# A change to a kernel

A Trainium2 kernel in Tile. Each change is traced through the code before it is run; then its result is given, and at the end why.

## The inputs

From the reference program:

~~~python
D_MODEL = 1024
BATCH = 1
SEQ = 512
DEPTH = 2
N_MEM = 256
HEAD_DIM = 64
ROPE_DIM = HEAD_DIM // 4
ROPE_THETA = 500000.0
RMS_EPS = 1e-6
N_TOK_HEADS = 12
N_MEM_HEADS = 4
MIX_WIDTH = (N_TOK_HEADS + N_MEM_HEADS) * HEAD_DIM
MEM_Q = N_MEM_HEADS * HEAD_DIM
D_FF = ((8 * D_MODEL // 3 + 255) // 256) * 256
Q_BLOCK = 128
DSA_KV_RANK = 128
DSA_NOPE = HEAD_DIM - ROPE_DIM
IDX_HEADS = 8
IDX_DIM = 64
DSA_TOPK_MAX = 256
DSA_COLS = [N_TOK_HEADS * HEAD_DIM, DSA_KV_RANK, ROPE_DIM,
            IDX_HEADS * IDX_DIM, IDX_DIM, IDX_HEADS, MEM_Q]
NSA_GROUPS = 2
NSA_HPG = N_TOK_HEADS // NSA_GROUPS
CMP_LEN = 32
CMP_STRIDE = 16
CMP_HIDDEN = 128
SLC_LEN = 64
SLC_TOP_MAX = 16
WIN = 512
NSA_Q_BLOCK = 64
FORCE_SCORE = 1e9
NSA_KV = NSA_GROUPS * HEAD_DIM
NSA_COLS = [N_TOK_HEADS * HEAD_DIM, NSA_KV, NSA_KV, NSA_KV, NSA_KV, NSA_KV, NSA_KV,
            N_TOK_HEADS * 3, MEM_Q]
N_A = (DEPTH + 1) // 2
N_B = DEPTH // 2
N_MIXERS = 2
N_GLA_LAYERS = (DEPTH + 1) // 2
def setup_inputs(seed=0):
    out = dict(first_inputs(seed))
    for name, value in second_inputs(seed + 1).items():
        if name != "x":
            out[name + "_2"] = value
    return out
def setup_inputs(seed=0):
    import zlib
    import numpy as np
    out = dict(_drawn_inputs(seed))
    spreads = {}
    factors = {'mem_norm': 8.0,
     'dsa_ckv_norm': 4.453,
     'nsa_cmp_pos_k': 64.0,
     'gla_b_gate_up_2': 8.0,
     'swa_sinks_2': 8.0,
     'ffn_norm': 3.913,
     'nsa_cmp_pos_v': 5.606,
     'nsa_cmp_k_w1': 4.038,
     'nsa_cmp_k_w2': 3.84}
    for name, (base, spread) in spreads.items():
        noise = np.random.default_rng([zlib.crc32(name.encode()), seed]).standard_normal(out[name].shape)
        drawn = base * np.exp(spread * noise) if base else spread * noise
        out[name] = __import__('jax').numpy.asarray(drawn.astype(out[name].dtype))
    for name, factor in factors.items():
        out[name] = (out[name] * factor).astype(out[name].dtype)
    return out
~~~

## The kernel

This version passes the check below. Parts that the changes do not touch are left out, as marked.

~~~python
import functools
from contextlib import ExitStack
import numpy as np
import concourse.bass as bass
import concourse.tile as tile
from concourse import mybir
from concourse._compat import with_exitstack
F32 = mybir.dt.float32
F32R = mybir.dt.float32r
AF = mybir.ActivationFunctionType
ALU = mybir.AluOpType
AX = mybir.AxisListType
P = 128
S = 512
D = 1024
KC = 8
# ... lines 17 to 33 left out
ALL = slice(0, S)
HALVES = (slice(0, 256), slice(256, 512))
G_ATTN, G_MEM, G_FFN, G_FIN, G_MIXPRE, G_MIXPOST, G_MLPPRE, G_MLPPOST = 0, 2, 4, 6, 7, 9, 11, 13
G_BOUT = 15
G_BIN = 16
def _consts():
# ... lines 40 to 46 left out
    ang = np.arange(S, dtype=np.float64)[:, None] * inv[None, :]
# ... lines 48 to 52 left out
    tok = np.arange(S).reshape(NB, P).T
# ... lines 54 to 61 left out
def run(fs):
    for f in fs:
        f()
# ... lines 65 to 70 left out
def mesh(a, b):
    out = []
    weave([functools.partial(out.append, f) for f in a], ([functools.partial(out.append, f) for f in b], 0, 1))
    return out
def weave(main, *fills):
    n, at = len(main), [0] * len(fills)
    for i, f in enumerate(main):
        f()
        for j, (fs, a, b) in enumerate(fills):
            while at[j] < len(fs) and (i + 1 - a * n) * len(fs) >= (at[j] + 1) * (b - a) * n:
                fs[at[j]]()
                at[j] += 1
    for j, (fs, a, b) in enumerate(fills):
        run(fs[at[j]:])
class Core:
# ... lines 86 to 95 left out
    def uid(self, s):
        self.n += 1
        return f"{s}_{self.n}"
    def blk(self, shape, dt, name):
        return self.bp.tile(list(shape), dt, tag="blk", name=self.uid(name))
    def pair(self, name):
        return self.blk([P, 2, S], F32R, name)
    def sm(self, shape, tag, bufs, dt=F32):
        return self.sp.tile(list(shape), dt, tag=tag, name=self.uid(tag), bufs=bufs)
    def lt(self, shape, tag, bufs, dt=F32):
        return self.lp.tile(list(shape), dt, tag=tag, name=self.uid(tag), bufs=bufs)
    def t2(self, shape=(P, S), dt=F32):
        return self.sm(shape, "t2", 3, dt)
    def t4(self, shape=(P, S), dt=F32):
        return self.sm(shape, "sm_s", 6, dt)
    def fd(self, shape=(P, S), dt=F32):
        return self.sm(shape, "fd", 2, dt)
    def t1(self, shape=(P, 256), dt=F32):
        return self.sm(shape, "t1", 4, dt)
    def psum(self, tag, dt=F32):
# ... lines 116 to 118 left out
        if tag == self.more:
            self.nm += 1
            if self.nm % (2 if tag == "acc" else 3) == 0:
                tag = "more"
        return self.pp.tile([P, 512], dt, tag=tag, name=self.uid(tag), bufs=1 if tag in ("acc", "more") else 2)
# ... lines 124 to 128 left out
    def acc(self):
        return self.psum("acc")
# ... lines 131 to 152 left out
    def sums(self, srcs, sl=ALL, scale=None):
        acc = self.sm([P, S], "rb", 2)
        if scale is None:
            for h in HALVES:
                if sl.start <= h.start and h.stop <= sl.stop:
                    self.sums_in(srcs(h), acc[:, h])
        else:
            for c, x in enumerate(srcs):
                o = self.t2() if c else acc
                self.A.activation(o[:, sl], x, AF.Square, scale=scale(c))
                if c:
                    self.V.tensor_tensor(acc[:, sl], acc[:, sl], o[:, sl], ALU.add)
        return self.sums_out(sl, acc)
    def sums_in(self, pairs, out, st=None, last=True):
        st = {} if st is None else st
        for x in pairs:
            o = self.t2([P, 2, 256])
            self.A.activation(o, x, AF.Square)
            if "a" in st:
                self.V.tensor_tensor(st["a"], st["a"], o, ALU.add)
            else:
                st["a"] = o
        if last:
            self.V.tensor_tensor(out, st["a"][:, 0], st["a"][:, 1], ALU.add)
    def sums_out(self, sl, acc):
        ps = self.gm()
        for b in range(sl.start // P, sl.stop // P):
            self.T.matmul(ps[:, b:b + 1], acc[:, b * P:(b + 1) * P], self.ones[:, 0:1], start=True, stop=True)
        return ps[:, sl.start // P:sl.stop // P]
    def rsqrt(self, v, n):
        s = self.sm([P, 16], "rs_s", 2)
        y = self.sm([P, 16], "rsq", 6)
        t = self.sm([P, 16], "rs_t", 2)
        self.A.activation(s[:, :n], v, AF.Sqrt)
        self.V.reciprocal(y[:, :n], s[:, :n])
        self.V.tensor_tensor(t[:, :n], y[:, :n], y[:, :n], ALU.mult)
        self.V.scalar_tensor_tensor(t[:, :n], t[:, :n], -0.5, v, ALU.mult, ALU.mult)
        self.V.scalar_tensor_tensor(y[:, :n], t[:, :n], 1.5, y[:, :n], ALU.add, ALU.mult)
        return y[:, :n]
    def meanv(self, ssum, n, dim, mul=None):
        v = self.sm([P, 16], "mv", 4)[:, :n]
        if mul is None:
            self.V.tensor_scalar(v, ssum, 1.0 / dim, EPS, ALU.mult, ALU.add)
        else:
            self.V.scalar_tensor_tensor(v, ssum, 1.0 / dim, mul, ALU.mult, ALU.mult)
            self.V.tensor_scalar(v, v, EPS, None, ALU.add)
        return v
    def rms(self, sl=ALL, srcs=None):
        srcs = srcs or self.xp
        n = (sl.stop - sl.start) // P
        return self.rsqrt(self.meanv(self.sums(srcs, sl), n, D), n)
    def xp(self, sl):
        return [self.x[:, c:c + 2, sl] for c in range(0, KC, 2)]
    def bcast(self, y, nb=NB, out=None):
        n = nb * P
        dg = self.t2()
        self.V.tensor_tensor(dg[:, :n].rearrange("p (b t) -> p b t", t=P),
                             self.ident[:, None, :].to_broadcast([P, nb, P]),
                             y[:, :, None].to_broadcast([P, nb, P]), ALU.mult)
        ps = self.gm()
        self.T.matmul(ps[:, :n], self.ones, dg[:, :n], start=True, stop=True)
        if out is None:
            out = self.sm([P, S], "rb", 2)[:, :n]
        self.A.activation(out, ps[:, :n], AF.Copy)
        return out
    def act_of(self, gain, sl=ALL, into=None):
        out = into or [self.pair("act") for _ in range(KC)]
        run(self.act_steps(gain, sl, out))
        return out
    def act_steps(self, gain, sl, out):
        return [lambda c=c: self.scaled(gain, sl, c, out[c][:, 0, sl], out[c][:, 1, sl]) for c in range(KC)]
    def act_half(self, gain, sl):
        ts = [self.blk([P, 2, 2, 256], F32R, "ah") for _ in range(4)]
        out = [(ts[c // 2][:, c % 2, 0], ts[c // 2][:, c % 2, 1]) for c in range(KC)]
        for c, o in enumerate(out):
            self.scaled(gain, sl, c, *o)
        return out
    def scaled(self, gain, sl, c, hi, lo):
        self.A.activation(hi, self.x[:, c, sl], AF.Copy, scale=gain(c))
        self.V.scalar_tensor_tensor(lo, self.x[:, c, sl], gain(c), hi.bitcast(F32), ALU.mult, ALU.subtract)
    def xs(self, sl=ALL):
        return [self.x[:, c, sl] for c in range(KC)]
    def gain(self, col, c):
        return self.gains[:, col * KC + c:col * KC + c + 1]
    def gainf(self, col):
        return lambda c: self.gain(col, c)
# ... lines 239 to 263 left out
    def tm_outer(self, act, ws, width):
        ps = [self.ps() for _ in range(NB)]
        for k in range(KC):
            for b, o in enumerate(ps):
# ... lines 268 to 270 left out
    def tr4(self, srcs, tag="gm"):
        ps = self.psum(tag, F32R)
        for j, x in enumerate(srcs):
# ... lines 274 to 297 left out
    def k_stack(self, src, out):
# ... lines 299 to 302 left out
        for i, st in enumerate((sh, sl)):
# ... lines 304 to 308 left out
    def rope(self, x, nh, eng=None, b0=0):
        e, nb = eng or self.G, x.shape[1]
        wide = lambda t, n: t[:, b0:b0 + nb, None, :].to_broadcast([P, nb, nh, n])
        t, u = (self.t1([P, nb, nh, 16]) for _ in range(2))
# ... lines 313 to 315 left out
        e.tensor_tensor(x[:, :, :, 0:16], t, u, ALU.add)
# ... lines 317 to 320 left out
    def softmax(self, sc, p, bias, m, z):
        self.V.tensor_tensor_reduce(p, sc, bias, -SCALE, 3.0e38, ALU.add, ALU.min, accum_out=m)
# ... lines 323 to 337 left out
        ps = self.psum("tr")
# ... lines 339 to 342 left out
    def causal_tasks(self, qk, half, biases, gate, done, last, engs):
        v = {}
        def task(blocks):
# ... lines 346 to 353 left out
            def softmax():
                w["p"] = self.t4()
                w["z"] = self.sm([P, 2], "sm_z", 6)
                m = self.sm([P, 2], "sm_m", 4)
                for i, (b, s) in enumerate(zip(blocks, cols)):
                    self.softmax(w["sc"][:, s], w["p"][:, s], biases[b], m[:, i:i + 1], w["z"][:, i:i + 1])
            def norm():
                r = self.sm([P, 2], "nm_r", 6)
                self.V.reciprocal(r[:, :nb], w["z"][:, :nb])
                for i, (b, s) in enumerate(zip(blocks, cols)):
# ... lines 364 to 393 left out
    def pv(self, acc, parts, start, stop):
        n = len(parts)
        def one(i, e):
            v, p, t0 = parts[i]
            return self.T.matmul(acc[e * 64:e * 64 + 64, t0:t0 + p[e].shape[-1]], v[e], p[e],
# ... lines 399 to 404 left out
    def causal_parts(self, half, vals, ps):
        if half == 0:
            return [((vals(c),) * 2, [p[:, s] for p in ps], c * P) for c, s in enumerate((slice(0, 256), slice(256, 384)))]
        return [((vals(c),) * 2, [p[:, c, t:] for p in ps], t) for c, t in enumerate((0, 0, 0, P))]
    def cat_pair(self, cat, j, pair, sl=ALL):
        self.split(pair, cat[j][:, 0, sl], cat[j][:, 1, sl])
    def mem_steps(self, layer, out):
# ... lines 412 to 415 left out
        def load(i):
            raw = self.wraw().rearrange("p (c t) -> p c t", c=4)
            hi, lo = (self.blk([P, 4, 256], F32R, "ma") for _ in range(2))
            self.nc.sync.dma_start(raw, self.a["memT"][:, 4 * i:4 * i + 4])
            if first:
                self.sums_in([raw[:, c:c + 2] for c in (0, 2)], sq[:, 0:256], st, i == 1)
            for c in range(4):
                g = self.gain(G_MEM + layer, 4 * i + c)
# ... lines 424 to 426 left out
        def stats():
            sl = slice(0, 256)
            r = self.rsqrt(self.meanv(self.sums_out(sl, sq), 2, D), 2)
            self.V.tensor_copy(self.mr, r)
            self.bcast(self.mr, 2, self.mrb)
        sq, st = first and self.sm([P, S], "rb", 2), {}
# ... lines 433 to 446 left out
        def values():
            pv = [self.gm(), self.gm()]
            for i in range(2):
                w = self.wunit(self.a["w_memv"][layer][:, i * 1024:(i + 1) * 1024], 1024, self.G)
                for c, ps in enumerate(pv):
# ... lines 452 to 457 left out
            for c, ps in enumerate(pv):
                self.A.activation(vt[:, c], ps[:, :256].rearrange("p (h d) -> p h d", h=4), AF.Copy,
                                  scale=self.mr[:, c:c + 1])
        return ([lambda i=i: load(i) for i in range(2)] + ([stats] if first else [])
                + [lambda u=u: keys(u) for u in range(2)] + [values])
    def mem_tasks(self, kv, cat, half):
        tasks = []
        for j in range(2):
            accs, buf = {}, {}
            tasks += [self.mem_task(kv, cat, j, half, i, accs, buf) for i in range(2)]
        return tasks
    def mem_task(self, kv, cat, j, half, i, accs, buf):
        w = {}
        b = 2 * half + i
        def s0():
            w["sc"] = sc = self.psum("ps")
            for e in range(2):
                kt = kv["k"][j]
                self.scores(cat[6 + j][:, e], b, (kt[:, 0, e], kt[:, 1, e]), 256, sc[:, e * 256:e * 256 + 256])
        def softmax():
            sc = w["sc"]
            m = self.sm([P, 2], "mm_m", 4)
            w["z"] = z = self.sm([P, 2], "mm_z", 6)
# ... lines 481 to 486 left out
        def norm():
            r = self.sm([P, 2], "nm_r", 6)
            self.V.reciprocal(r, w["z"])
            for e in range(2):
                self.normalize(w["p"][:, e * 256:e * 256 + 256], r[:, e:e + 1], None, "G")
        def trans():
            w["ps"] = self.transposes(w["p"], 512)
        def s2():
            if i == 0:
                buf["b"] = self.blk([P, 4, 256], F32, "pt")
            self.pt_copy(buf["b"][:, :, i * P:(i + 1) * P], w["ps"].rearrange("p (c t) -> p c t", t=P))
        def s3():
            if i == 0:
                return
            accs["a"] = acc = self.acc()
            self.pv(acc, [([kv["v"][0][:, c, 2 * j + e] for e in range(2)],
                           [buf["b"][:, 2 * e + c] for e in range(2)], 0) for c in range(2)], True, True)
        def s4():
            if i:
                self.pair_half(accs["a"], cat, 6 + j, half)
        return s0, softmax, norm, trans, s2, s3, s4
    def pair_half(self, acc, cat, j, half):
        self.cat_pair(cat, j, acc[:, 0:256], slice(half * 256, half * 256 + 256))
    def proj(self, cat, w, sl, evac, tag="any", eng=None):
        def step(u):
            wu, ps = self.wunit(w[u], eng=eng), self.psum(tag)[:, sl]
            self.gemm_fm(cat, [wu], [ps], sl)
            evac(u, ps)
        return [functools.partial(step, u) for u in range(KC)]
    def feed(self, nh, chunk, w_down, out):
        groups, hid = _groups(nh), {}
        def up(gi, act, sl=ALL, tag="any", eng=None):
            def step(i, j):
                t = hid.setdefault((gi, i), None) or self.pair("hid")
                hid[gi, i] = t
                chunk(j, t, act, sl, tag, eng)
            return [functools.partial(step, i, j) for i, j in enumerate(groups[gi])]
        def down(gi, sl=ALL):
            gk = len(groups[gi])
            nper = 8 // gk
            def step(u):
                w = self.wunit(w_down[groups[gi][0] + u])
                for i in range(nper):
                    ps = self.ps()[:, sl]
                    for k in range(gk):
                        s = slice((i * gk + k) * P, (i * gk + k + 1) * P)
                        self.mm3(ps, (w[0][:, s], w[1][:, s]), self.part(hid[gi, k], sl), k == 0, k == gk - 1)
                    out(u * nper + i, ps, sl, gi == 0)
            return [functools.partial(step, u) for u in range(KC // nper)]
        return up, down, len(groups) - 1
    def hidden(self, sl):
        return (self.t1(), self.t1()) if sl.stop - sl.start <= 256 else (self.t4(), self.t4())
    def glu(self, layer, cat):
        h0, h1 = HALVES
        gain = self.gainf(G_FFN + layer)
        w_in, w_o, v = self.a["w_ffn"][layer], self.a["w_o"][layer], {}
        def add(n, ps, sl):
            self.V.tensor_tensor(self.x[:, n, sl], ps, self.x[:, n, sl], ALU.add)
        def chunk(j, o, act, sl, tag, eng):
            ws = [self.wunit(w_in[u], eng=eng) for u in (j, FF1 + j)]
            if sl == ALL:
                outs = [self.psum(tag), self.psum(tag)]
            else:
                ps = self.psum(tag)
                outs = [ps[:, 0:256], ps[:, 256:512]]
            for w, ps in zip(ws, outs):
                self.gemm_fm(act, [w], [ps], sl)
            t, u = self.hidden(sl)
            self.V.tensor_tensor(t, outs[0], v["rb"][:, sl], ALU.mult)
            self.A.activation(t, t, AF.Silu)
            self.V.tensor_tensor(u, outs[1], v["rb"][:, sl], ALU.mult)
            self.G.tensor_tensor(u, u, t, ALU.mult)
            self.split(u, o[:, 0, sl], o[:, 1, sl], eng)
        up, down, last = self.feed(FF1, chunk, self.a["w_down"][layer], lambda n, ps, sl, first: add(n, ps, sl))
        def stats(sl):
            if sl == h0:
                v["rb"] = self.sm([P, S], "rb", 2)
            self.bcast(self.rms(sl), 2, v["rb"][:, sl])
        ah = []
        def first():
            ah.extend(self.act_half(gain, h0))
# ... lines 568 to 579 stand in the diff
                run(down(gi - 1))
            run(down(last))
        return fill, rest
    def post_steps(self, m, ss, gcol, sl, r2=None):
        nb = (sl.stop - sl.start) // P
        v = {}
        def stats():
            v["y"] = y = self.post_norm(ss(), sl, r2)
            for i, t in enumerate(m()):
                if i % 2:
                    self.V.tensor_scalar(t, t, y[:, i:i + 1], None, ALU.mult)
                else:
                    self.A.activation(t, t, AF.Copy, scale=y[:, i:i + 1])
        def group(i):
            ps = self.gm()
            n = nb * P
            for c in range(2):
                for j, t in enumerate(m()):
                    f = slice((2 * i + c) * P, (2 * i + c + 1) * P)
                    self.T.transpose(ps[:, c * n + j * P:c * n + (j + 1) * P], t[:, f], self.ident)
            for c in range(2):
                x = self.x[:, 2 * i + c, sl]
                self.V.scalar_tensor_tensor(x, ps[:, c * n:(c + 1) * n], self.gain(gcol, 2 * i + c), x, ALU.mult, ALU.add)
        return stats, group
    def post_norm(self, ss, sl, r2):
        nb = (sl.stop - sl.start) // P
        b = slice(sl.start // P, sl.stop // P)
        ssum = self.sm([P, 16], "pns", 2)[:, :nb]
        self.V.tensor_tensor(ssum, ss[:, b, 0], ss[:, b, 1], ALU.add)
        if r2 is None:
            return self.rsqrt(self.meanv(ssum, nb, D), nb)
        r4 = self.sm([P, 16], "pn4", 2)[:, :nb]
        self.V.tensor_tensor(r4, r2[:, b], r2[:, b], ALU.mult)
        y = self.rsqrt(self.meanv(ssum, nb, D, r4), nb)
        self.V.tensor_tensor(y, y, r2[:, b], ALU.mult)
        return y
    def square_sum(self, src, out):
        self.A.activation(self.t2(), src, AF.Square, accum_out=out)
    def tok_unit(self, w, parts, outs, blocks, start, stop):
        for b, ps in zip(blocks, outs):
            for j, x in enumerate(parts):
                self.mm3(ps, self.part(x, slice(b * P, (b + 1) * P)), [y[:, j * 512:(j + 1) * 512] for y in w],
                         start and j == 0, stop and j == len(parts) - 1)
    def mixer_out(self, layer, cat, w, bias, nxt, tag="any", eng=None):
        h0, h1 = HALVES
        gain = self.gainf(G_MLPPRE + layer)
        w_up, w_down, mt, v = self.a["w_up"][layer], self.a["w_down2"][layer], {}, {}
        blocks = lambda sl: range(sl.start // P, sl.stop // P)
        fs = lambda g: slice(g * 512, g * 512 + 512)
        def mix(sl, tag="any", eng=None):
            box = {}
            def step(u):
                g = u // 4
                if u == 0:
                    mt[sl.start] = [self.blk([P, D], F32, "m") for _ in blocks(sl)]
                if u % 4 == 0:
                    box["ps"] = [self.psum(tag) for _ in blocks(sl)]
                wu = self.wunit(w[u], eng=eng)
                self.tok_unit(wu, cat[2 * (u % 4):2 * (u % 4) + 2], box["ps"], blocks(sl), u % 4 == 0, u % 4 == 3)
                if u % 4 < 3:
                    return
                for b, m, ps in zip(blocks(sl), mt[sl.start], box["ps"]):
                    if bias is None:
                        self.square_sum(ps, v["ss"][:, b, g:g + 1])
                        self.A.activation(m[:, fs(g)], ps, AF.Copy)
                    else:
                        self.V.tensor_tensor(m[:, fs(g)], ps, v["bias"][:, fs(g)], ALU.add)
                        self.square_sum(m[:, fs(g)], v["ss"][:, b, g:g + 1])
            return [functools.partial(step, u) for u in range(KC)]
        def both(group, b):
            out = []
            for i in range(KC // 2):
                out += [functools.partial(group, i)] + b[i * 2:(i + 1) * 2]
            return out
        def post(sl):
            stats, group = self.post_steps(lambda: mt[sl.start], lambda: v["ss"], G_MIXPOST + layer, sl)
            return [stats] + both(group, self.act_steps(gain, sl, v["act"]))
        def chunk(j, o, act, sl, tag, eng):
            w, ps = self.wunit(w_up[j], eng=eng), self.psum(tag)[:, sl]
            self.gemm_fm(v["act"], [w], [ps], sl)
# ... lines 660 to 665 left out
        def up(gi, sl=ALL):
            def step(i):
                t = hid.setdefault((gi, i), None) or self.pair("hid")
                hid[gi, i] = t
                chunk(4 * gi + i, t, None, sl, "any", None)
            return [functools.partial(step, i) for i in range(4)]
        def down(gis, sl=ALL):
            box = {}
            def step(g, n):
# ... lines 675 to 677 left out
                if n == 0:
                    box["ps"] = [self.ps() for _ in blocks(sl)]
                tail = nxt is None and sl == h1 and g == 1 and n >= 2 * len(gis) - 2
# ... lines 681 to 683 left out
                for b, ps in zip(blocks(sl), box["ps"]):
# ... lines 685 to 692 left out
                    else:
                        self.V.tensor_tensor(o, ps, o, ALU.add)
                    if gi == last:
                        self.square_sum(o, v["fss"][:, b, g:g + 1])
                        if nxt is None:
                            self.V.scalar_tensor_tensor(o, o, v["r2"][:, b:b + 1], v["gain"][:, fs(g)],
# ... lines 699 to 702 left out
        def rows(name, i):
            t = self.blk([P, D], F32, name)
            self.nc.sync.dma_start(t, self.a["rows"][:, i])
            return t
        v["act"] = [self.pair("act") for _ in range(KC)]
        v["ss"], v["fss"] = (self.sm([P, NB, 2], t, 1) for t in ("mss", "fss"))
        if bias is not None:
            v["bias"] = rows("bias", bias)
        fill = mix(h0, tag, eng)
        def x_rows():
            v["xt"] = [self.blk([P, D], F32, "xt") for _ in range(NB)]
# ... lines 714 to 719 left out
        def result_of(bs):
            n, b = len(bs), slice(bs[0], bs[-1] + 1)
            va = self.sm([P, 16], "pns", 2)[:, :n]
            self.V.tensor_tensor(va, v["fss"][:, b, 0], v["fss"][:, b, 1], ALU.add)
            self.V.tensor_tensor(va, va, v["r4"][:, b], ALU.mult)
            self.V.tensor_scalar(va, va, EPS, None, ALU.add)
            y = self.rsqrt(va, n)
            for i, b in enumerate(bs):
                for g in range(2):
                    o = v["xt"][b][:, fs(g)]
                    self.V.scalar_tensor_tensor(o, v["f"][b][:, fs(g)], y[:, i:i + 1], o, ALU.mult, ALU.add)
                    self.nc.sync.dma_start(self.a["out"][b][:, fs(g)], o)
        def rest():
            weave(mix(h1), (post(h0), 0, 0.8))
            weave(up(0, h0) + up(1, h0), (post(h1), 0, 0.5))
            run(up(0, h1))
            run(up(1, h1))
            r = self.rms()
            r2 = self.sm([P, 16], "mlp_r2", 2)
            self.V.tensor_tensor(r2[:, :NB], r, r, ALU.mult)
            if nxt is None:
                v["r2"], v["r4"] = r2, self.sm([P, 16], "pn4", 2)
                self.V.scalar_tensor_tensor(v["r4"][:, :NB], r2[:, :NB], 1.0 / D, r2[:, :NB], ALU.mult, ALU.mult)
            f = v["f"] = [self.blk([P, D], F32, "f") for _ in range(NB)]
            run(down([0]))
            if nxt is None:
                v["gain"] = rows("gain", 1)
                weave(up(2), (x_rows(), 0, 1))
            for gi in range(2, last + 1):
                if nxt is not None or gi > 2:
                    run(up(gi))
                if gi < last:
                    run(down([gi - 1]))
            late = []
            for sl in HALVES:
                weave(down([last - 1, last], sl), (late, 0, 0.8))
                if nxt is None:
                    late = [lambda: result_of(list(blocks(h0)))] if sl == h0 else []
                else:
                    stats, group = self.post_steps(lambda sl=sl: [f[b] for b in blocks(sl)], lambda: v["fss"],
                                                   G_MLPPOST + layer, sl, r2)
                    late = [stats] + both(group, nxt(sl))
            return late
        return fill, rest
    def start(self, first=0):
# ... lines 765 to 767 left out
        self.x = self.cp.tile([P, KC, S], F32, name="x")
# ... lines 769 to 799 left out
    def layer0(self):
# ... lines 801 to 806 left out
        qx = [self.blk([P, NB, 256], F32, "qx") for _ in range(2)]
        for b in range(NB):
            self.evac_to(ms, 216, rstd)(b, p0[b])
        for g in range(2):
            run(self.tm_steps(act, w[1 + g], 256, self.evac_to(qx[g], 256, rstd), ("gm", "any", "gm", "gm"), b0=1))
        self.V.tensor_copy(self.identr, self.ident)
        qT, tqs, odd = [None] * KC, [None] * 4, {}
        qi = [self.pair("qi") for _ in range(4)]
        ki, kk, vv = self.pair("ki"), self.pair("kk"), self.lt([P, NB, 64], "vv", 1)
# ... lines 816 to 822 left out
        def logits(b, h):
# ... lines 824 to 832 left out
            elif h % 2:
                self.G.tensor_tensor(r[:, :n], r[:, :n], wh.to_broadcast([P, n]), ALU.mult)
                self.G.tensor_tensor(odd[b], odd[b], r[:, :n], ALU.add)
            else:
                self.V.scalar_tensor_tensor(biases[b], r[:, :n], wh, biases[b] if h else self.bias[b],
                                            ALU.mult, ALU.add)
            if h == 7:
                self.V.tensor_tensor(biases[b], biases[b], odd[b], ALU.add)
# ... lines 841 to 847 left out
        def shared():
# ... lines 849 to 854 left out
            r = self.rsqrt(self.meanv(ss[:, :4], 4, 128), 4)
# ... lines 856 to 875 left out
        def stacks(g):
# ... lines 877 to 879 left out
            def heads():
                dst.extend(self.pair("qT") for _ in range(2))
# ... lines 882 to 889 left out
            logs.append(self.stack_steps([(qx[g][:, b], b, qi[2 * g:2 * g + 2]) for g in range(2)], "ps")
                        + [part(logits, b, h) for h in range(8)])
# ... lines 892 to 894 left out
        run(q3[:2] + mem[:2])
        fill = q3[2:] + mesh(mem[2:], stacks(3)) + q_steps(0)
        run(logs[0])
        weave([part(top, 1, i) for i in range(16)], (logs[1] + logs[2] + [shared], 0, 1),
# ... lines 899 to 901 left out
        st = steps(mem + heads[0] + heads[1], self.OFFS)
        n0 = len(mem) + len(heads[0]) + self.OFFS[-1]
        fill, rest = self.glu(0, qT)
        weave(st[:n0], (mesh(q_steps(1), stacks(0)), 0, 0.27), (mesh(q_steps(2), stacks(1)), 0.27, 0.4),
              (stacks(2), 0.4, 0.55), ([part(top, b, i) for b in (2, 3) for i in range(16)], 0, 0.75))
        weave(st[n0:], (fill, 0, 1))
        rest()
    def dsa_tasks(self, j, qT, kk, vv, biases, half):
        ps, out = [], []
        def products(p):
            ps.append(p)
            if len(ps) == 2:
                self.accs[j, half] = acc = self.acc()
                self.pv(acc, self.causal_parts(half, lambda c: vv[:, c], ps), True, True)
# ... lines 916 to 919 left out
    def pair_last(self, cat, j, half):
        return lambda: self.pair_half(self.accs.pop((j, half)), cat, j, half)
    def layer1(self):
        self.more, self.evacs = "gm", "AAV"
        act = self.act_of(self.gainf(G_ATTN + 1))
        w1 = [self.blk([P, 8, P], F32, "w1") for _ in range(4)]
        for i, t in enumerate(w1):
# ... lines 927 to 930 left out
        pc = [self.ps() for _ in range(2)]
        self.gemm_fm(act, ws, pc)
        rstd = self.rms()
        rb = self.bcast(rstd)
        kcs = self.blk([P, 2, S], F32, "kcs")
        for i in range(2):
            self.V.tensor_tensor(kcs[:, i], pc[i], rb, ALU.mult)
        tk = [self.blk([P, NB, 256], F32, "tk") for _ in range(2)]
# ... lines 939 to 945 left out
        def gates():
            self.A.activation(gf, gf, AF.Exp, scale=-1.0)
            self.V.tensor_scalar(gf, gf, 1.0, None, ALU.add)
# ... lines 949 to 956 left out
        def keys(br):
            self.rope(tk[br][:, :, 0:128].rearrange("p b (g d) -> p b g d", d=64), 2)
            kT.append([self.pair("kT") for _ in range(2)])
# ... lines 960 to 962 left out
        def prep(g):
# ... lines 964 to 966 left out
            def heads():
                dst.extend(self.pair("qT") for _ in range(2))
# ... lines 969 to 985 left out
        weave(main, (self.compress(kcs, w1, w2, kcm, vcm) + [spread], 0, 0.3), ([lambda br=br: keys(br) for br in range(2)], 0.3, 0.5),
# ... lines 987 to 990 left out
        st = steps(mem + heads[0] + heads[1], self.OFFS)
        n0 = len(mem) + len(heads[0]) + self.OFFS[-1]
        fill, rest = self.glu(1, qT)
        weave(st[:n0], (prep(1), 0, 0.25), (prep(2), 0.25, 0.55))
        weave(st[n0:], (fill, 0, 1))
        rest()
    def compress(self, kcs, w1, w2, kcm, vcm):
        def step(i):
            kc4 = kcs[:, i].rearrange("p (n c t) -> p t n c", c=8, t=2)
            st = [self.t2([P, 2, 32, 8]) for ab in range(2)]
            for g in range(2):
                for par in range(2):
                    for ab in range(2):
                        pos = self.pos[g * 64:g * 64 + 64, i, par, ab * 8:ab * 8 + 8]
                        (self.G if ab else self.V).tensor_tensor(
                            st[ab][par * 64:par * 64 + 64, g], kc4[g * 64:g * 64 + 64, par],
                            pos[:, None, :].to_broadcast([64, 32, 8]), ALU.add)
# ... lines 1008 to 1013 left out
            t, u = (self.t1([P, 2, 32]) for _ in range(2))
# ... lines 1015 to 1017 left out
            self.V.tensor_scalar(t, t, 0.044715, 1.0, ALU.mult, ALU.add)
            self.V.tensor_tensor(t, t, y, ALU.mult)
            self.A.activation(t, t, AF.Tanh, scale=0.7978845608028654)
            self.V.tensor_scalar(t, t, 0.5, 0.5, ALU.mult, ALU.add)
# ... lines 1022 to 1038 left out
    def cmp_steps(self, g, tqs, kcm, gate, cTs):
# ... lines 1040 to 1046 left out
        def probs():
# ... lines 1048 to 1059 left out
            self.V.tensor_tensor(s, s, wide(self.cmpb), ALU.add)
# ... lines 1061 to 1064 left out
            self.V.tensor_reduce(m, s, AX.X, ALU.add)
# ... lines 1066 to 1069 left out
        def trans():
# ... lines 1071 to 1073 left out
            cTs[g] = cT = self.blk([P, S], F32, "cT")
            self.A.activation(cT, pt, AF.Copy)
        return [functools.partial(queries, i) for i in range(2)] + [probs], trans
    def nsa_tasks(self, j, qT, kT, vT, cTs, vz, gate, half):
        g, out = j // 3, []
        t = slice(half * 256, half * 256 + 256)
        def products(br, ps, p):
# ... lines 1081 to 1083 left out
            parts = self.causal_parts(half, lambda c: vT[br][:, c, g], ps)
            if br == 0:
                self.accs[j, half] = self.acc()
            else:
                parts.append(([vz[:, (2 * j + e) % 4, g] for e in range(2)], [cTs[j // 2][:, t]] * 2, 0))
            self.pv(self.accs[j, half], parts, br == 0, br == 1)
# ... lines 1090 to 1098 left out
    def layer2(self):
        self.more = "acc"
# ... lines 1101 to 1107 left out
        V.tensor_scalar(vv[:, 0:4], self.sums(self.xp), 1.0 / D, EPS, ALU.mult, ALU.add)
        s2 = self.sums(self.xs(), scale=self.gainf(G_FIN))
        e1 = self.sm([P, 16], "pn4", 2)[:, :4]
        V.tensor_scalar(e1, vv[:, 0:4], EPS, None, ALU.mult)
        V.scalar_tensor_tensor(vv[:, 4:8], s2, 1.0 / D, e1, ALU.mult, ALU.add)
        r = self.lt([P, 8], "r12", 1)
        V.tensor_copy(r, self.rsqrt(vv, 8))
        r1, r12 = r[:, 0:4], r[:, 4:8]
        rb = self.bcast(r12)
        rb1 = self.bcast(r1)
# ... lines 1118 to 1120 left out
        def v_evac(h):
            ts = [self.blk([P, 2, 2, 256], F32R, "v") for _ in range(2)]
# ... lines 1123 to 1133 left out
        pq, pk = self.acc(), self.acc()
# ... lines 1135 to 1145 left out
        la = [self.blk([P, 2, S], F32, "la") for _ in range(2)]
        ge = [self.blk([P, 2, S], F32, "ge") for _ in range(2)]
# ... lines 1148 to 1168 left out
        weave(gates, (v_steps(1), 0, 1))
        def final(c):
            t = self.t2()
            self.G.tensor_tensor(t, self.x[:, c], rb1, ALU.mult)
            self.A.activation(self.x[:, c], t, AF.Copy, scale=self.gain(G_FIN, c))
        finals = [functools.partial(final, c) for c in range(KC)]
        cat = []
        cur = self.gla_decay(0, la, rb)
        self.gla_qk(cur, pq, pk)
        prev = []
        for h in range(4):
            fill, nxt = [], {}
            if h < 3:
                fill = [lambda h=h: nxt.update(self.gla_decay(h + 1, la, rb))]
# ... lines 1183 to 1191 left out
            weave(prev + self.gla_steps(cur, vp.pop(h)), (fill, 0, 1))
            prev = [lambda cur=cur, h=h: cat.extend(self.gla_out(cur, sgs.pop(h), "gm" if h == 3 else "any"))]
            cur = nxt
        run(prev)
        def nxt(sl):
            self.act = self.act or [self.pair("act") for _ in range(KC)]
            return self.act_steps(self.gainf(G_MIXPRE + 1), sl, self.act)
        fill, rest = self.mixer_out(0, cat, self.a["w_glao"], None, nxt)
        run(fill)
        self.late = rest()
    def gla_decay(self, h, la, rb):
        V, st = self.V, {}
        st["dec"] = dec = self.lt([P, NB, 2], "dec", 2)
        st["db"] = db = self.lt([P, NB], "decb", 2)
        ps = self.ps()
# ... lines 1207 to 1209 left out
        st["e"], st["ki"], st["qd"] = (self.t4(), self.t4(),
                                       self.blk([P, S], F32, "qd"))
        e, ki = st["e"], st["ki"]
        self.A.activation(e, ps, AF.Exp)
        self.A.activation(ki, ps, AF.Exp, scale=-1.0)
        V.tensor_copy(dec, e[:, 63::64].rearrange("p (b c) -> p b c", c=2))
        V.tensor_tensor(db, dec[:, :, 0], dec[:, :, 1], ALU.mult)
        V.tensor_tensor(e, e, rb, ALU.mult)
        V.tensor_tensor(ki, ki, rb, ALU.mult)
# ... lines 1219 to 1227 left out
    def gla_steps(self, st, vs):
        V, kx, ki, qd, dec, db = self.V, st["e"], st["ki"], st["qd"], st["dec"], st["db"]
        at, ke, qs = self.pair("at"), self.pair("ke"), self.pair("qs")
# ... lines 1231 to 1258 left out
        def block(b):
            if b % 2 == 0:
                os.append(self.acc())
# ... lines 1262 to 1266 left out
            if b < NB - 1:
# ... lines 1268 to 1272 left out
                else:
                    V.scalar_tensor_tensor(sn, state[-1][0], db[:, b:b + 1], pd[:, :256], ALU.mult, ALU.add)
# ... lines 1275 to 1280 left out
    def gla_out(self, st, sg, tag):
        r = self.rsqrt(self.meanv(st["ss"][:, :4], 4, 256), 4)
        cat = [self.pair("cat") for _ in range(2)]
# ... lines 1284 to 1289 left out
        for c in range(2):
            self.split(pts[c], cat[c][:, 0], cat[c][:, 1])
        return cat
    def layer3(self):
# ... lines 1294 to 1296 left out
        rb = self.lt([P, S], "rb", 1)
        kh = [self.pair("kh") for _ in range(2)]
        vv = self.blk([P, NB, 2, 64], F32, "vv")
        qT = [None] * KC
        outs = [self.psum(t) for t in ("ps", "tr", "ps", "tr", "tr", "acc")]
        def unit(u, sl):
            self.gemm_fm(act, [self.wunit(w[u])], [outs[u][:, sl]], sl)
        stats = lambda sl: self.bcast(self.rms(sl), 2, rb[:, sl])
        late, self.late = self.late, []
        for sl in HALVES:
            weave([functools.partial(unit, u, sl) for u in range(6)], (late + [lambda sl=sl: stats(sl)], 0, 0.6))
            late = []
        bias = lambda u: self.gains[:, G_BIN * KC + u:G_BIN * KC + u + 1]
        def queries(j, ps):
            t = self.t2()
            self.V.tensor_tensor(t, ps, rb, ALU.mult)
            qT[j] = self.pair("qT")
            for e in range(2):
# ... lines 1315 to 1318 left out
                self.V.scalar_tensor_tensor(st[ro], t[r], bs, st[r].bitcast(F32), ALU.add, ALU.subtract)
# ... lines 1320 to 1331 left out
        run(q4[:-1])
        for u in range(2):
            t, f = self.t2(), self.t2()
            self.V.tensor_tensor(t, outs[u], rb, ALU.mult)
            self.V.tensor_scalar(f, t, bias(u), None, ALU.add)
# ... lines 1337 to 1353 left out
        st = steps([self.swa_task(j, 2 * half + i, qT, kh, vv, bufs, ns)
                    for half in range(2) for j in range(KC) for i in range(2)], self.OFFS)
        n0 = 2 * KC + self.OFFS[-1]
        fill, rest = self.mixer_out(1, qT, self.a["w_swao"], 0, None, "gm", self.G)
        weave(st[:n0], (q4[-1:] + [f for j in range(5, KC) for f in q_steps(j)], 0, 0.58))
        weave(st[n0:], (fill, 0, 1))
        run(rest())
    def swa_task(self, j, b, qT, kh, vv, bufs, ns):
# ... lines 1362 to 1369 left out
        def softmax():
            sc = w["sc"]
            w["z"] = z = self.sm([P, 2], "mm_z", 6)
            m = self.sm([P, 2], "mm_m", 4)
            w["p"] = p = self.t4()
            for e in range(2):
                h = 2 * j + e
                o = slice(e * 256, e * 256 + n)
                self.V.tensor_tensor_reduce(p[:, o], sc[:, o], self.swa[:, 256 - n:256], -SCALE, ns[:, h:h + 1],
                                            ALU.add, ALU.min, accum_out=m[:, e:e + 1])
                self.A.activation(p[:, o], p[:, o], AF.Exp, bias=m[:, e:e + 1], scale=-1.0, accum_out=z[:, e:e + 1])
            w["sk"] = sk = self.lt([P, 2], "sk", 4)
            self.G.tensor_tensor(sk, self.sinks[:, 2 * j:2 * j + 2], m, ALU.add)
            self.A.activation(sk, sk, AF.Exp)
        def norm():
            self.G.tensor_tensor(w["z"], w["z"], w["sk"], ALU.add)
            r = self.sm([P, 2], "nm_r", 6)
# ... lines 1387 to 1401 left out
        def s3():
# ... lines 1403 to 1405 left out
            self.accs[j, half] = acc = self.acc()
            self.pv(acc, [((vv[:, c, g],) * 2,
# ... lines 1408 to 1414 left out
def body(ctx, tc, a, layers=(0, 1, 2, 3), ffn=True):
# ... lines 1416 to 1420 left out
    run(k.late)
# ... lines 1422 to 1443 left out
def pack(i):
# ... lines 1445 to 1447 left out
    o["xT"] = np.ascontiguousarray(f("x")[0].T.reshape(KC, P, S).transpose(1, 0, 2))
# ... lines 1449 to 1457 left out
    for n, v in enumerate(gains):
# ... lines 1459 to 1467 left out
    for n, k in enumerate(("nsa_cmp_pos_k", "nsa_cmp_pos_v")):
# ... lines 1469 to 1472 left out
    o["w_dsa"] = _tm(np.concatenate([dsa[:, 1424:1488], dsa[:, 1488:1496], dsa[:, 768:896], dsa[:, 896:912],
                                     np.zeros((D, 40), np.float32), dsa[:, 912:1424], dsa[:, 0:768],
# ... lines 1475 to 1485 left out
    o["w_o"] = np.stack([_fm(f("w_o")[l]) for l in range(2)])
# ... lines 1487 to 1497 left out
    o["rows"] = np.ascontiguousarray(np.broadcast_to(
        np.stack([f("swa_b_out_2")[0], f("ln_mlp_post_2")[1]]).reshape(1, 2, D), (P, 2, D)))
    return o
def kernel(**inputs):
# ... lines 1502 to 1510 left out
    args["out"] = nc.dram_tensor("out_0_dram", (NB, P, D), F32, kind="ExternalOutput").ap()
# ... lines 1512 to 1514 left out
    return np.ascontiguousarray(r.results[0]["out_0_dram"].reshape(S, D))[None]
~~~

## The check

Each version is built for the chip and then run in the instruction-level simulator with its race detector on. The run must end, and the outputs must be finite and agree with the reference within bounds. A version can fail by a data race, a semaphore race, a deadlock, NaN or inf, wrong values, a read of memory that it has not written, or a refusal by the build. The simulator fills memory that was never written with NaN and refuses most reads of bytes that still belong to an earlier tile. Tile gives a tile its slot at its first write; tiles of one tag take their slots in the order in which the code first writes them, while other ready work may be reordered; a deadlock over slots is found when the kernel is built. The race detector takes semaphore waits and drains, with what follows from them, as order. Queue order serves between TensorE's matmuls and transposes, except in the row-tile case below; on another engine it does not order a compute instruction's write after an earlier compute instruction's read, whatever the distance. It also counts as data races, when nothing orders them, two engines on one PSUM bank and 32-partition quadrant, reads included; two matmuls from different row tiles of one tiling mode into one bank and quadrant; and two Pool instructions in which different Q7 cores both read or both write the same 16 partitions, the cores being counted from each operand's start partition. A wait on an engine's compute instruction covers its earlier compute instructions. Most reads of SBUF or PSUM bytes last written under another tensor's name are refused, padding included.

## Change 1, to the kernel above

~~~diff
--- before.py
+++ after.py
@@ -568,12 +568,27 @@
             stats(h0)
         fill = (self.proj(cat, w_o, h0, lambda u, ps: add(u, ps, h0), "gm", self.G) + [first]
                 + up(0, ah, h0, "gm", self.G))
+        def late_half():
+            act = [self.pair("act") for _ in range(KC)]
+            acc, st = self.sm([P, S], "rb", 2), {}
+            parts = self.act_steps(gain, h1, act)
+            for c, f in enumerate(self.proj(cat, w_o, h1, lambda u, ps: add(u, ps, h1))):
+                f()
+                if c:
+                    parts[c - 1]()
+                if c % 2 == 0 and c:
+                    self.sums_in([self.x[:, c - 2:c, h1]], None, st, False)
+            parts[KC - 1]()
+            self.sums_in([self.x[:, KC - 2:KC, h1]], acc[:, h1], st)
+            def stats():
+                r = self.rsqrt(self.meanv(self.sums_out(h1, acc), 2, D), 2)
+                self.bcast(r, 2, v["rb"][:, h1])
+            return act, stats
         def rest():
-            run(self.proj(cat, w_o, h1, lambda u, ps: add(u, ps, h1)))
-            act = [self.pair("act") for _ in range(KC)]
-            weave(up(1, ah, h0), (self.act_steps(gain, h1, act) + [lambda: stats(h1)], 0, 0.8))
+            act, stats1 = late_half()
+            stats1()
             weave(up(0, act, h1), (self.act_steps(gain, h0, act), 0, 1))
-            run(up(1, act, h1))
+            run(up(1, act))
             run(down(0))
             for gi in range(2, last + 1):
                 run(up(gi, act))
~~~

### Trace

1. Hunk contents, in order.
   - New `late_half()`: allocates eight `act` pairs (tag `blk`) and one `acc` (tag `rb`, 2 slots). It runs `proj(cat, w_o, h1, ...)` step by step, interleaving `act_steps(gain, h1, act)` and `sums_in` on pairs of `self.x` chunks (tag `t2`, 3 slots). It returns `act` and a closure `stats`.
   - `rest()`: the block `run(self.proj(...h1))`, the `act` allocation and the weave of `up(1, ah, h0)` with `act_steps` and `stats(h1)` are removed. `late_half()` and `stats1()` take their place.
   - `run(up(1, act, h1))` becomes `run(up(1, act))`, so group 1 is computed over all 512 tokens from `act`, using two PSUM tiles per chunk and `t4` hidden tiles.

2. Interleave indices. Proj step u ends in `add(u, ps, h1)`, which writes `x[:, u, h1]`.
   - c=0: only step 0 runs.
   - c=1: step 1, then `parts[0]` reads `x[:, 0, h1]`, written at c=0.
   - c=2: step 2, then `parts[1]`, then `sums_in([x[:, 0:2, h1]])`. Chunks 0 and 1 are final.
   - c=4: step 4, `parts[3]`, sums of chunks 2:4.
   - c=7: step 7, `parts[6]`, no sums since 7 is odd.
   - After the loop: `parts[7]`, then sums of `x[:, 6:8, h1]` with `last=True`.

   The chunks summed are 0:2, 2:4, 4:6 and 6:8, each once and each after its adds. No stale residual is read, and Tile derives the V-to-A waits from the tile accesses.

3. `sums_in` with `out=None`. Is `None` ever written? With `last=False` the method stops after the loop, so `out` is untouched. The final call passes `acc[:, h1]`, shape [128, 256], and adds `st["a"][:, 0]` and `st["a"][:, 1]`, each [128, 256]. The shapes agree, and `st` is one dictionary carried through all four calls.

4. `t2` slots. The first square becomes `st["a"]` and stays live to the end. Squares two to four are each read by one add and then released. With 3 slots, one is held and two are left. Could the fourth square wait on the slot of `st["a"]`? Slots come from a free pool, so it takes the one its finished predecessor gave back. `act_steps` calls `scaled`, which takes no `t2`, and the printed parts of `proj` take none either. The body of `wunit` is left out, but any short-lived `t2` there would find the two remaining slots. `bcast` takes its `dg` after `st["a"]` is dead.

5. `rb` slots. `first` ran `stats(h0)`, which created `v["rb"]` and wrote its h0 half; the `acc` of `rms(h0)` was dead after its matmuls. Now `v["rb"]` holds one slot and the new `acc` takes the other. `sums_out(h1, acc)` runs b=2 and 3, reading `acc[:, 256:384]` and `acc[:, 384:512]`. Both lie in the written half, so the unwritten h0 half is not touched. It writes `ps[:, 2:3]` and `ps[:, 3:4]` and returns `ps[:, 2:4]`, exactly those columns.

6. Statistic closure. `meanv(..., 2, D)` gives [128, 2], `rsqrt(..., 2)` returns two columns, and `bcast(r, 2, v["rb"][:, h1])` fills 256 columns. The removed `stats(h1)` formed the same expression through `rms(h1)`. The inner name `stats` is local to `late_half`; `first` still resolves the outer one. The matmul targets a `gm` PSUM tile and is read by V, both legal.

7. `blk` slots. `act` was first written after `cat` had its last read; now `act[0]` to `act[6]` are written between proj steps that still read all of `cat`. Live by then are up to 8 `cat`, 8 `act`, and hid group 0 (4, if groups are of four, as `nper = 8 // gk` suggests), with 4 `ah` blocks until the last h0 chunk of `fill` has read them. The `bufs` of this pool is in left-out lines. If slots ran short, would that close a cycle? An act write waits for a free slot. The proj steps that would free `cat` read `cat`, weights and PSUM and write `x`; none reads `act`, and `proj` prints no `blk` allocation. The squares read only `x`. Tag order constrains only `blk` first writes, and other ready work may pass, so proj can finish, release `cat`, and let act proceed. The printed lines show no cycle.

8. `up(1, act)` over ALL. Who writes the h0 half of `act`? The line before weaves `up(0, act, h1)` with `act_steps(gain, h0, act)`, whose leftovers `weave` flushes before it returns. All eight h0 halves are therefore written. They read `x[:, c, h0]`, complete since `fill` ran `proj` on h0 and not altered before `down(0)`. The h1 halves come from `late_half`. `v["rb"]` has h0 from `first` and h1 from `stats1`.

9. Completeness of `hid`. Group 0: h0 in `fill` from `ah`, h1 in `rest` through the same dictionary entry. Group 1: newly made by `setdefault`, both halves written in one chunk with `o[:, 0, ALL]` and `o[:, 1, ALL]`. `down(0)` and later `down(1)` read full halves, all written. Nothing reads `ah` after `fill`, so dropping `up(1, ah, h0)` leaves no orphan reader.

10. PSUM and engines for the wide chunk. `outs = [psum(tag), psum(tag)]` gives two whole 512-column fp32 banks, within the one-bank matmul limit the Trainium skill's PSUM page states. The half form put two accumulation groups into one bank; the wide form separates them, so one group's `first_mm` cannot clear the other's bits. V reads each bank into `t4` tiles, 2 of 6; the Pool multiply takes only SBUF, as that page requires. Tile orders engines per bank, and the wide tiles are ordinary pool tiles.

11. Weighing. Values are the same sums and products as before, regrouped. The riskiest new access is the early first write of `act[0..6]` while `cat` is live. It is closed by `parts[c - 1]()` having no consumer inside `proj`, so a shortage only delays. The remaining doubt lies in the unprinted `wunit`, `gemm_fm` and pool sizes. The forecast is that the version will pass.

Verdict before the run: it passes the check (chance of passing: 88 in 100).

### Result

The version passed the check. It also gave the right result on a Trainium2 chip.

## Why change 1 passed

A near version read memory that it had not written, or went out of bounds:

~~~text
RuntimeError: Attempt to read data for sbuf tensor rb_672_3097 (id: 490) accessed memory that's uninitialized
~~~

From that version to this one:

~~~diff
--- before.py
+++ after.py
@@ -587,5 +587,6 @@
         def rest():
             act, stats1 = late_half()
-            weave(up(0, act, h1), ([stats1], 0, 0.5), (self.act_steps(gain, h0, act), 0, 1))
+            stats1()
+            weave(up(0, act, h1), (self.act_steps(gain, h0, act), 0, 1))
             run(up(1, act))
             run(down(0))
~~~

The order decides it. `late_half` returns `stats` unrun, and that closure holds the only write of the h1 half of `v["rb"]`: `self.bcast(r, 2, v["rb"][:, h1])`. Each chunk of `up(0, act, h1)` reads that half in `self.V.tensor_tensor(t, outs[0], v["rb"][:, sl], ALU.mult)`. In this version `stats1()` stands on its own line before the weave, so the write comes first in the code and Tile can make the reads wait for it.

The near version passed `([stats1], 0, 0.5)` as a fill. `weave` calls `f()` of the main list before it looks at any fill, so at least the first chunk reads the half before the write is traced. If the group has four chunks (`_groups` is not printed), the test `(i + 1) * 1 >= 1 * 0.5 * 4` first holds at i=1, so two chunks come too early. Tile orders accesses in the sequence the code gives them; it cannot make a read wait for a later write. `v["rb"]` had only its h0 half from `first`, and the message reports an uninitialized read of an SBUF tensor named `rb_672_3097`. It does not name the reader; the chunk's multiply is the likely one. The rule comes from `weave` and the check's statement on unwritten memory.

The trace in hindsight. The outcome was right, but the risk that mattered got half a line. Step 8 has "h1 from `stats1`", without testing that `stats1()` precedes the first chunk of `up(0, act, h1)`; step 11 ranked the early `act` writes first instead.

Step 7 is false in "`act[0]` to `act[6]` are written between proj steps that still read all of `cat`": at c=7 step 7 runs before `parts[6]`, so only `act[0]` to `act[5]` come before the last proj step. Step 11 repeats it as "`act[0..6]` while `cat` is live".

Step 7's slot argument rested on left-out lines, the pool's `bufs` and `wunit`; step 4 also rested on `wunit`. The pass settles that no slot deadlock arises and that the wide group 1 gives right values.

To carry over. When a statistic's write is moved into a closure beside a `weave`, check that it is called before the main list's first reader: this `weave` runs a main step before any fill, and Tile orders accesses only as the code issues them.
